# A change to a kernel

A Trainium2 kernel in raw Bass. Each change is traced through the code before it is run; then its result is given, and at the end why.

## The inputs

From the reference program:

~~~python
D_MODEL = 1024
BATCH = 1
SEQ = 512
DEPTH = 2
MEM_LEN = 256
SB_HEADS = 8
SB_HEAD_DIM = 64
SB_WIDTH = SB_HEADS * SB_HEAD_DIM
SB_BLOCK = 128
GDN_HEADS = 4
GDN_HEAD_DIM = 128
GDN_WIDTH = GDN_HEADS * GDN_HEAD_DIM
GDN_CHUNK = 64
CONV_WIDTH = 4
MIX_WIDTH = SB_WIDTH + GDN_WIDTH
OFF_SB = 3 * SB_WIDTH
OFF_GQKV = OFF_SB + 3 * GDN_WIDTH
OFF_GZ = OFF_GQKV + GDN_WIDTH
OFF_GA = OFF_GZ + GDN_HEADS
N_IN = OFF_GA + GDN_HEADS
XATTN_HEADS = 4
XATTN_HEAD_DIM = D_MODEL // XATTN_HEADS
D_FF = 2816
RMS_EPS = 1e-6
L2_EPS = 1e-6
F32 = jnp.float32
HEAD_DIM = 64
D_MIX = D_MODEL
N_HEADS_FOX = D_MIX // (2 * HEAD_DIM)
N_HEADS_DIL = D_MIX // (2 * HEAD_DIM)
D_FOX = N_HEADS_FOX * HEAD_DIM
D_DIL = N_HEADS_DIL * HEAD_DIM
N_IN_2 = 4 * D_FOX + N_HEADS_FOX + 4 * D_DIL
PLE_DIM = 256
ROPE_THETA = 500000.0
ROPE_DIM = HEAD_DIM // 4
DILATED_PATTERNS = ((128, 1), (512, 4), (2048, 16))
BLOCK = 128
EPS = 1e-6
NEG = -1e30
FORGET_BIAS_INIT = 3.0
_drawn_inputs = setup_inputs
def setup_inputs(seed=0):
    out = dict(first_inputs(seed))
    for name, value in second_inputs(seed + 1).items():
        if name != "x":
            out[name + "_2"] = value
    return out
def setup_inputs(seed=0):
    import zlib
    import numpy as np
    out = dict(_drawn_inputs(seed))
    spreads = {}
    factors = {'ffn1_norm': 4.939,
     'sb_out_norm': 4.295,
     'gdn_out_norm': 6.884,
     'xattn_norm': 8.0,
     'mem_norm': 8.0,
     'ffn2_norm': 7.545,
     'final_norm': 3.119,
     'norm_g_2': 3.229,
     'b_f_2': 47.808,
     'qk_norm_g_2': 5.925,
     'ple_norm_g_2': 12.395}
    for name, (base, spread) in spreads.items():
        noise = np.random.default_rng([zlib.crc32(name.encode()), seed]).standard_normal(out[name].shape)
        drawn = base * np.exp(spread * noise) if base else spread * noise
        out[name] = jnp.asarray(drawn.astype(out[name].dtype))
    for name, factor in factors.items():
        out[name] = (out[name] * factor).astype(out[name].dtype)
    return out
~~~

## The kernel

This version passes the check below. Parts that the changes do not touch are left out, as marked.

~~~python
import numpy as np
import concourse.bass as bass
from concourse import mybir
F32 = mybir.dt.float32
F32R = mybir.dt.float32r
I32 = mybir.dt.int32
ALU = mybir.AluOpType
ACT = mybir.ActivationFunctionType
AX = mybir.AxisListType
P = 128
D = 1024
S = 512
# ... lines 13 to 15 left out
TB = S // P
# ... lines 17 to 22 left out
SB_HEADS, SB_DIM = 8, 64
GD_HEADS, GD_DIM = 4, 128
# ... lines 25 to 27 left out
LEVELS = 7
HALF = P // 2
# ... lines 30 to 40 left out
    at, off = {}, 0
    for name, n in parts:
        at[name] = (off, n)
# ... lines 44 to 57 left out
        at, n = CON[name]
# ... lines 59 to 70 left out
        at = CON["levels"][0] + n * HALF
        c[:, at:at + HALF] = (i // (2 * b) == j // (2 * b)) & (i // b % 2 == 1) & (j // b % 2 == 0)
    at = CON["levels"][0] + (LEVELS - 1) * HALF
    c[:, at:at + HALF] = i == j
    half = ROPE_DIM // 2
# ... lines 76 to 92 left out
        at = CON["dilated"][0] + (TB - 1 - n) * P
# ... lines 94 to 97 left out
class Signal:
    def __init__(self, k, name, count):
        self.sem, self.base = k.semaphore(name), k.claim(name, count)
    def at(self, n):
        return self.sem, self.base + n
class Chain:
    def __init__(self, eng, signal, n=0):
# ... lines 105 to 123 left out
class Kernel:
    RAWS, HIGHS, BANKS = 3, 2, 4
    PARTS = (4, 2)
    def __init__(self, nc, slabs):
# ... lines 128 to 131 left out
        keep = self.keep
# ... lines 133 to 135 left out
        raw = self.top
        self.raw = keep("slab_raw", [P, self.RAWS, SLAB])
# ... lines 138 to 145 left out
        self.ones = keep("ones", [P, P])
        self.fin = keep("final_gain", [P, KC])
        self.fold = keep("final_and_next_gain", [P, KC])
        self.sumsq_at = self.top
# ... lines 150 to 155 left out
        self.ps = nc.alloc_psum_tensor("banks", [P, 8, S], F32)
# ... lines 157 to 165 left out
        self.sums = nc.alloc_semaphore("sums_added")
# ... lines 167 to 182 left out
    def semaphore(self, name):
# ... lines 184 to 198 left out
    def at(self, name, shape, offset, dt=F32):
        return self.nc.alloc_sbuf_tensor_at(name, shape, dt, offset=offset)
    def scratch(self, name, shape, offset, dt=F32):
        return self.at(name, shape, self.region + offset, dt)
    def keep(self, name, shape, dt=F32):
# ... lines 204 to 207 left out
        at = self.counts.get(what, 0)
        self.counts[what] = at + n
        return at
    def c(self, name, lo=0, n=None):
        at, size = CON[name]
        return self.con[:, at + lo:at + lo + (size - lo if n is None else n)]
# ... lines 214 to 217 left out
    def first_load(self, sp, q):
        part, a, b = self.first_parts(0)[q]
        t = slice(a * 2 * P, b * 2 * P)
        sp.dma_start(self.raw[:, 0, t], self.slabs[self.order[0][0]][:, t]).then_inc(self.x_in[a], 16)
    def first_high(self, act, g, q):
        part, a, b = self.first_parts(g)[q]
# ... lines 224 to 227 left out
    def first_low(self, dve, g, q):
        part, a, b = self.first_parts(g)[q]
# ... lines 230 to 234 left out
        for part, a, b in self.first_parts(g):
# ... lines 236 to 266 left out
        ins = self.nc.vector.tensor_tensor(self.wl[:, g % self.RAWS, t], self.raw[:, g % self.RAWS, t],
                                           self.wh[:, g % self.HIGHS, t].bitcast(F32), ALU.subtract)
# ... lines 269 to 271 left out
        return lambda at, n=P: (self.wh[:, g % self.HIGHS, at:at + n], self.wl[:, g % self.RAWS, at:at + n])
# ... lines 273 to 290 left out
def run(k, stages):
    with k.nc.Block() as block:
        @block.sync
        def _(sp):
            for st in stages:
                st.sync(sp)
        @block.gpsimd
        def _(pool):
            for st in stages:
                st.gpsimd(pool)
        @block.scalar
        def _(act):
            for st in stages:
                st.scalar(act)
        @block.vector
        def _(dve):
            for st in stages:
                st.vector(dve)
        @block.tensor
        def _(pe):
            for st in stages:
                st.tensor(pe)
# ... lines 313 to 361 left out
        mm = nc.tensor.matmul(k.ps[:, 7, :], k.ones[:], k.sumsq[:], start=True, stop=True)
# ... lines 363 to 402 left out
class FoldedX(NextX):
# ... lines 404 to 408 left out
    def scalar(self, act, c):
# ... lines 410 to 413 left out
        k.nc.scalar.activation(self.sum2[:] if c == 0 else self.sq2[:, c % 2, :], k.h[:, c, :], ACT.Square,
                               scale=k.fin[:, c:c + 1]).then_inc(self.squared.sem, 1)
# ... lines 416 to 429 left out
        self.first, self.logs = k.sq[:, 0, :], k.sq[:, 1, :]
# ... lines 431 to 452 left out
        nc.scalar.activation(self.first, self.logs, ACT.Exp, scale=-0.5).then_inc(self.scaled.sem, 1)
# ... lines 454 to 464 left out
        for n, (a, logs) in enumerate(((k.rstd, self.logs), (k.rcol, self.col_logs[:]))):
# ... lines 466 to 476 left out
    def __init__(self, slabs, at, width, moving, evac, kind="pair", extra=None, before=None):
        self.slabs, self.at, self.width, self.moving, self.evac = slabs, at, width, moving, evac
        self.kind, self.extra, self.before = kind, extra, before
class Job:
    def __init__(self, n, sem, value):
        self.n, self.bank, self.sem, self.value = n, n % Kernel.BANKS, sem, value
# ... lines 483 to 599 left out
        for tb in range(blocks):
# ... lines 601 to 612 left out
        for tb, job in enumerate(jobs):
# ... lines 614 to 627 left out
        job, half = self.jobs[s + 1 - i % 2][0], FC // 2
# ... lines 629 to 670 left out
        self.dest, self.rows, self.cols, self.scale, self.then = dest, rows, cols, scale, then
# ... lines 672 to 677 left out
        to, of = self.dest[:, 2 * i + n, 0:self.cols], k.ps[:, jobs[n].bank, 0:self.cols]
# ... lines 679 to 688 left out
        of = k.ps[:, jobs[n].bank, :].rearrange("p (t c) -> p t c", c=2 * P)
        to = self.dest[:, 2 * n:2 * n + 2, i * 2 * P:(i + 1) * 2 * P]
        r = self.columns[:, 2 * n:2 * n + 2].unsqueeze(2).broadcast_to([P, 2, 2 * P])
        ins = k.nc.vector.tensor_tensor(to, of, r, ALU.mult)
# ... lines 693 to 697 left out
        to = self.dest[:, n, i // 2 * S:(i // 2 + 1) * S]
# ... lines 699 to 702 left out
        self.scale, self.next_x = scale, next_x
# ... lines 704 to 721 left out
        to = (self.silu, self.hid)[n][:, i % 2, :]
# ... lines 723 to 869 left out
        for half in range(2):
# ... lines 871 to 875 left out
    at, n = PAR1[name]
    return k.par1[:, l, at:at + n]
def par2(k, l, name):
    at, n = PAR2[name]
    return k.par2[:, l, at:at + n]
class HeadNorm(Side):
# ... lines 882 to 912 left out
    def turns(self, p):
        return sum(1 for q in range(p + 1) if self.jobs[q // self.PAIRS][3] is not None)
    def scalar(self, act, s):
        nc, ps = self.k.nc, self.k.ps
        for p, t, a, job in self.turned(s, 3):
# ... lines 918 to 920 left out
            nc.scalar.activation(self.turn_hi[:], a, ACT.Copy).then_inc(self.turn_hi_ready.sem, 1)
        for p, a, job, is_q in self.due(s, 1):
# ... lines 923 to 929 left out
            nc.scalar.activation(self.sq_hi[:], self.buf(p), ACT.Copy).then_inc(self.hi_ready.sem, 1)
        for p, a, job, is_q in self.due(s, 2):
# ... lines 932 to 936 left out
            nc.scalar.activation(self.buf(p), self.buf(p), ACT.Exp, scale=-0.5).then_inc(self.rstd_ready.sem, 1)
    def tensor(self, pe, s):
        nc, ps = self.k.nc, self.k.ps
# ... lines 940 to 972 left out
        nc, ps = self.k.nc, self.k.ps
# ... lines 974 to 991 left out
class TokenProducts(Side):
# ... lines 993 to 1000 left out
        self.weights_ready = Signal(k, "tokenproducts_weights_ready", 1)
# ... lines 1002 to 1008 left out
    def vector(self, dve, s):
        nc = self.k.nc
        if s == 0:
            dve.wait_ge(*self.zeroed.at(1))
            nc.vector.tensor_tensor(self.scaled[:, :, 0:8], self.w, self.gain[:, 0:KC].unsqueeze(2).broadcast_to([P, KC, 8]),
                                    ALU.mult).then_inc(self.weights_ready.sem, 1)
# ... lines 1015 to 1021 left out
    def tensor(self, pe, s):
        k, nc = self.k, self.k.nc
        if s == 2:
            pe.wait_ge(*self.weights_ready.at(1))
# ... lines 1026 to 1037 left out
class ForgetGates(Side):
# ... lines 1039 to 1044 left out
        self.logs = Signal(k, "forgetgates_logs", 2)
        self.soft_ready = Signal(k, "forgetgates_soft_ready", 1)
        self.rows_ready = Signal(k, "forgetgates_rows_ready", 1)
        self.chained = Signal(k, "forgetgates_chained", 7)
    def scalar(self, act, s):
        nc, e = self.k.nc, self.e
        if s == 5:
            act.wait_ge(*self.prepared.at(1))
            nc.scalar.activation(e[:], e[:], ACT.Exp).then_inc(self.logs.sem, 1)
            act.wait_ge(*self.logs.at(1))
            nc.scalar.activation(e[:], e[:], ACT.Ln, bias=1.0).then_inc(self.logs.sem, 1)
    def vector(self, dve, s):
        k, nc, H = self.k, self.k.nc, HEADS2
        a, e = self.y[:, :, 0:H], self.e
        if s == 5:
            chain = Chain(dve, self.chained)
            bias = self.b_f.unsqueeze(1).broadcast_to([P, TB, H])
# ... lines 1062 to 1066 left out
        elif s == 6:
            chain = Chain(dve, self.chained, 3)
            dve.wait_ge(*self.logs.at(2))
            chain(nc.vector.tensor_tensor(a, a, e[:], ALU.max))
            copies = self.y[:].rearrange("p t (g n) -> p t g n", n=32)[:, :, 1:4, 0:H]
            nc.vector.tensor_copy(copies, a.unsqueeze(2).broadcast_to([P, TB, 3, H])).then_inc(self.soft_ready.sem, 1)
        elif s == 7:
            chain = Chain(dve, self.chained, 4)
            sums = k.ps[:, 6, :]
# ... lines 1076 to 1082 left out
    def tensor(self, pe, s):
        if s == 7:
            pe.wait_ge(*self.soft_ready.at(1))
# ... lines 1086 to 1090 left out
class SplitInput(Side):
    def __init__(self, k, src, hi, lo, buf, after):
        self.k, self.src, self.hi, self.lo, self.buf, self.after = k, src, hi, lo, buf, after
        self.landed = Signal(k, "splitinput_landed", 16)
        self.hi_ready = Signal(k, "splitinput_hi_ready", 1)
    def sync(self, sp):
        sp.wait_ge(*self.after)
        sp.dma_start(self.buf[:], self.src).then_inc(self.landed.sem, 16)
    def scalar(self, act, s):
        if s == 1:
            act.wait_ge(*self.landed.at(16))
            self.k.nc.scalar.activation(self.hi[:], self.buf[:], ACT.Copy).then_inc(self.hi_ready.sem, 1)
# ... lines 1103 to 1106 left out
Z_COLS = 1280
KEY_AT = ({0: 0, 1: 512, 3: 896, 2: 1024}, {2: 1280, 0: 1536, 1: 2048, 3: 2432})
ITEMS = (("o", 0), ("q", 0), ("q", 1), ("q", 2), ("q", 3), ("o", 1), ("k", 0), ("k", 1), ("k", 2), ("k", 3),
            ("o", 2), ("o", 3))
UNITS = TB * GD_HEADS
# ... lines 1112 to 1124 left out
        self.clamped = Signal(k, "gate_clamped", 1)
        self.rated = Signal(k, "gate_exp", 2)
        self.soft = Signal(k, "gate_log", 1)
        self.g_ready = Signal(k, "gate_g", 1)
        self.sums = Signal(k, "gate_sums", 1)
        self.gc_kept = Signal(k, "gate_gc", 1)
        self.kend_sum = Signal(k, "gate_kend", 1)
        self.exps = Signal(k, "gate_exps", 2)
# ... lines 1133 to 1135 left out
class Mixer(Stage):
    PAIRS = SB_HEADS // 2
    BATCH = ((), (0,), (1, 2, 3, 4, 5), (6, 7, 8, 9, 10))
    def __init__(self, k, l, x, qk, v, raw, z, ab, tokens, memT, gain, kt):
        self.k, self.l, self.x, self.qk, self.v, self.raw, self.z, self.tokens = k, l, x, qk, v, raw, z, tokens
        self.memT, self.mem_gain = memT, gain
        at = hbm(STREAM1, l * SLABS1, "gdn")
        k.order += [(hbm(STREAM1, l * SLABS1, "sb_v") + 1, SLAB)] + [(at + s, SLAB) for s in range(SB_HEADS)]
        k.order.append((hbm(STREAM1, l * SLABS1, "xa_k"), SLAB))
        self.g0 = k.claim("slab", 2 + SB_HEADS) + 1
# ... lines 1146 to 1148 left out
        assert k.BANKS == 4 and self.v_ready[1] % 4 == 0
        self.kt = kt
# ... lines 1151 to 1164 stand in the diff
        self.dec, self.egrow, self.lt, self.kb, self.kbg, self.kend = (
            big(n, at) for n, at in (("decay", 33664), ("exp_g_row", 41856), ("l_transposed", 50048),
# ... lines 1167 to 1176 left out
        self.mem_lo = k.scratch("memory_lo", [P, KC, M], 16384, F32R)
        self.mem_hi = k.scratch("memory_hi", [P, KC, M], 0, F32R)
# ... lines 1179 to 1192 stand in the diff
        self.hi_ready, self.lo_ready = signal("mixed_hi", 4), signal("mixed_lo", 4)
        self.grow_ready, self.brow_ready = signal("gd_grow", TB), signal("gd_brow", TB)
        self.egrow_done, self.diff_done, self.dec_exp = signal("gd_egrow", TB), signal("gd_diff", TB), signal("gd_dec_exp", TB)
        self.dec_masked, self.qdec = signal("gd_dec_masked", TB), signal("gd_qdec", TB)
        self.kb_ready, self.turned, self.kept = signal("gd_kb", TB), signal("gd_turned", TB), signal("gd_kept", TB)
        self.vb_kept, self.kq_ready = signal("gd_vb_kept", TB), signal("gd_kq", TB)
        self.products, self.lt_ready = signal("gd_products", TB), signal("gd_lt", TB)
        self.dec_ready, self.dt_chain, self.dt_ready = signal("gd_qkt", TB), signal("gd_level0", TB), signal("gd_dt", TB)
        self.levels = [1 << n for n in range(1, LEVELS - 1)]
        steps = 2 * len(self.levels) + 2
        self.lm_ready, self.d_ready = signal("inv_masked", 2 * len(self.levels)), signal("gd_d", TB + 2 * len(self.levels))
        self.m1_ready, self.m1_copied = signal("inv_m1", steps), signal("gd_d_turned", steps)
# ... lines 1205 to 1217 left out
    def heads(self, base, c):
        return self.raw[:, base:base + GD_HEADS, c * P:(c + 1) * P]
    def item(self, j):
        kind, n = ITEMS[j]
        data = self.o[:, n, :] if kind == "o" else self.raw[:, (0 if kind == "q" else 4) + n, :]
        batch = [b.index(j) for b in self.BATCH if j in b]
        return data, self.squares[:, j % 6, :], self.k.ps[:, 3 + batch[0] if batch else 3, :]
    def head(self, a, c):
# ... lines 1226 to 1231 stand in the diff
            k.load(sp, self.g0 + s + 3)
        sp.wait_ge(*self.turned.at(TB))
        sp.dma_start(self.mem[:], self.memT.rearrange("(c p) s -> p c s", p=P)).then_inc(self.mem_landed.sem, 16)
# ... lines 1235 to 1247 stand in the diff
            nc.gpsimd.tensor_tensor(e, q, e, ALU.mult).then_inc(self.qdec.sem, 1)
            if c == TB - 1:
                self.pool_masks(pool, 0, 0)
            pool.wait_ge(*self.dec_exp.at(c + 1))
            for h in range(GD_HEADS):
                d = self.dec[:, c * GD_HEADS + h, :]
                ins = nc.gpsimd.affine_select(out=d, in_=d, compare_op=ALU.is_ge, fill=0.0, base=0,
                                              pattern=[[1, P]], channel_multiplier=-1)
            ins.then_inc(self.dec_masked.sem, 1)
        level = self.mask(1).unsqueeze(1).broadcast_to([P, GD_HEADS, HALF])
# ... lines 1258 to 1300 left out
    def tensor(self, pe):
        k, nc, ps = self.k, self.k.nc, self.k.ps
        qk, v, g = self.qk, self.v, self.gates
        sc = self.scores()
        xh, xl = self.x
        def scores(p):
# ... lines 1307 to 1334 stand in the diff
            else:
                pe.wait_ge(*self.o_copied.at(p))
            for b in range(TB):
                n = S - b * P
                for c in range(2):
                    at = KEY_AT[c][b]
                    mm = nc.tensor.matmul(ps[64 * c:64 * c + 64, 2, b * P:S],
                                          v[:, b, (2 * p + c) * SB_DIM:(2 * p + c + 1) * SB_DIM],
                                          self.prob[:, at:at + n], start=b == 0, stop=b == TB - 1,
                                          skip_group_check=True)
            mm.then_inc(self.o_ready.sem, 1)
        def slab(s, a, b):
            w = k.weights(self.g0 + s)
            for n in range(a, b):
                c, i = divmod(n, KC)
                mm = k.products(ps[:, c, :], w((i * 2 + c) * P), (xh[:, i, :], xl[:, i, :]), i == 0, i == KC - 1)
            return mm
# ... lines 1352 to 1376 left out
        for p in range(self.PAIRS):
            slab_ready(2 * p)
            if p == 0:
                pe.wait_ge(k.bank_free, self.banks_ready[1])
                slab(0, 8, 16)
                pe.wait_ge(k.bank_free, self.v_ready[1])
# ... lines 1383 to 1390 stand in the diff
                nc.tensor.matmul(ps[:, 2, UNITS:2 * UNITS], k.ones[:], g.g[:], start=True, stop=True) \
# ... lines 1392 to 1401 stand in the diff
                scores(p + 1)
# ... lines 1403 to 1412 left out
    def base(self, c):
        b = 4 * ((c + 1) % 2)
        return b, b + 1, b + 2, b + 3
    def tensor_rows(self, pe, c):
# ... lines 1417 to 1421 left out
        elif c == 1:
            pe.wait_ge(*self.banks_free.at(SB_HEADS))
# ... lines 1424 to 1430 left out
        if c >= 2:
            pe.wait_ge(*self.kept.at(c - 1))
# ... lines 1433 to 1439 left out
    def tensor_queries(self, pe, c):
        if c:
            pe.wait_ge(*(self.lt_ready, self.vb_kept, self.kept)[c - 1].at(TB))
# ... lines 1443 to 1452 left out
            nc.tensor.transpose(self.bank(grow)[:, h, :], self.heads(4, c)[:, h, :], k.c("ident"))
        pe.wait_ge(*self.kb_ready.at(c + 1))
        for h in range(GD_HEADS):
            mm = nc.tensor.transpose(self.bank(brow)[:, h, :], self.heads(8, c)[:, h, :], k.c("ident"))
# ... lines 1457 to 1463 left out
    def tensor_product(self, pe, n, g):
        nc = self.k.nc
        if n == 0:
            pe.wait_ge(*(self.kept, self.vb_kept)[g].at(3))
# ... lines 1468 to 1478 left out
    def tensor_change(self, pe, n, g):
# ... lines 1480 to 1483 left out
        for u in range(8 * g, 8 * g + 8):
            for r in range(2):
                rows = self.rows(r)
                mm = nc.tensor.matmul(self.change_bank(g)[rows, u - 8 * g, :], self.m1[rows, u, :],
                                      self.odd(self.dh[rows, u:u + 1, :], n), start=True, stop=True,
                                      skip_group_check=True)
# ... lines 1490 to 1515 left out
    def tensor_solve(self, pe, c):
        nc, H = self.k.nc, GD_HEADS
# ... lines 1518 to 1541 left out
    def tensor_scan(self, pe):
        k, nc, H = self.k, self.k.nc, GD_HEADS
# ... lines 1544 to 1553 left out
        for c in range(TB):
            if c >= 1:
# ... lines 1556 to 1562 left out
                if c == 1:
                    pe.wait_ge(*self.mem_split.at(1))
                    pe.wait_ge(k.split_done, self.g0 + SB_HEADS + 1)
# ... lines 1566 to 1577 left out
            for h in range(H):
                u = c * H + h
# ... lines 1580 to 1582 left out
                mm = nc.tensor.matmul(self.bank(6 + c % 2)[:, h, :], self.vn[:, c % 2, h, :], self.dec[:, u, :],
                                      start=c == 0, stop=True)
# ... lines 1585 to 1605 stand in the diff
            if j >= 6:
                act.wait_ge(*self.normed.at(j - 5))
            if kind == "o":
                act.wait_ge(*self.o_copied.at(n + 1))
# ... lines 1610 to 1612 left out
        def log(j):
# ... lines 1614 to 1616 left out
            nc.scalar.activation(sq, bank, ACT.Ln, scale=w, bias=v * EPS).then_inc(self.logged.sem, 1)
        def root(j):
# ... lines 1619 to 1647 stand in the diff
                nc.scalar.activation(g.bg[:], k.ps[:, 2, 0:UNITS], ACT.Exp).then_inc(g.exps.sem, 1)
                nc.scalar.activation(g.egl[:], k.ps[:, 2, UNITS:2 * UNITS], ACT.Exp).then_inc(g.exps.sem, 1)
                nc.scalar.activation(g.kend[:], g.kend[:], ACT.Exp).then_inc(g.kend_ready.sem, 1)
# ... lines 1651 to 1654 left out
            if p >= 1:
                for c in range(4 * p - 4, 4 * p):
                    act.wait_ge(*self.conv_ready.at(c + 1))
                    nc.scalar.activation(raw[:, c, :], self.acc[c % 4], ACT.Silu).then_inc(self.conv_silu.sem, 1)
            if p == 1:
                nc.scalar.activation(g.beta[:].rearrange("p (t n) -> p t n", n=GD_HEADS), g.ab[:, :, GD_HEADS:8],
                                     ACT.Sigmoid).then_inc(g.beta_ready.sem, 1)
# ... lines 1662 to 1676 left out
        for n in range(last):
# ... lines 1678 to 1688 left out
            for c in range(KC)[4 * n - 4:4 * n] if n in (1, 2) else ():
                ins = nc.scalar.activation(self.mem_hi[:, c, :], self.mem[:, c, :], ACT.Copy,
                                           scale=self.mem_gain[:, c:c + 1])
# ... lines 1692 to 1694 left out
        for c in range(TB):
            act.wait_ge(*self.w_ready.at(c + 1))
            nc.scalar.activation(self.of(self.kbg, c), self.bank(c), ACT.Copy).then_inc(self.w_copied.sem, 1)
# ... lines 1698 to 1702 left out
    def scalar_rows(self, act, c):
# ... lines 1704 to 1706 left out
        nc.scalar.activation(self.of(self.egrow, c), self.bank(grow), ACT.Exp).then_inc(self.egrow_done.sem, 1)
    def scalar_decay(self, act, c):
        nc = self.k.nc
        act.wait_ge(*self.diff_done.at(c + 1))
        nc.scalar.activation(self.of(self.dec, c), self.of(self.dec, c), ACT.Exp).then_inc(self.dec_exp.sem, 1)
    def scalar_keep(self, act, c, part):
# ... lines 1713 to 1716 left out
        to, col = (self.kend, g.kend) if part else (self.kbg, g.bg)
        for h in range(GD_HEADS):
            u = c * GD_HEADS + h
            ins = nc.scalar.activation(to[:, u, :], self.bank(self.base(c)[0])[:, h, :], ACT.Copy, scale=col[:, u:u + 1])
        if part:
            ins.then_inc(self.kept.sem, 1)
    def scalar_product(self, act, n, g):
        act.wait_ge(*self.m1_ready.at(self.step(n, g)))
        self.k.nc.scalar.activation(self.m1[:, self.group(g), :], self.product_bank(g), ACT.Copy) \
            .then_inc(self.m1_copied.sem, 1)
    def scalar_last_product(self, act, g):
        act.wait_ge(*self.m1_ready.at(self.step(len(self.levels), g)))
        self.k.nc.scalar.activation(self.m1[HALF:P, self.group(g), :], self.last_banks(g)[0], ACT.Copy) \
# ... lines 1730 to 1759 stand in the diff
            else:
                dve.wait_ge(k.half_done, self.v_half)
            of = ps[:, 2 - 2 * n, :].rearrange("p (t c) -> p t c", c=2 * P)
            r = k.rcol[:, 2 * n:2 * n + 2].unsqueeze(2).broadcast_to([P, 2, 2 * P])
            nc.vector.tensor_tensor(self.v[:, 2 * n:2 * n + 2, 2 * P:4 * P], of, r, ALU.mult).then_inc(k.bank_free, 1)
        def evacuate(s):
            dve.wait_ge(k.slab_used, self.g0 + s + 1)
            if s == SB_HEADS - 1:
                dve.wait_ge(*self.conv_silu.at(12))
            to = raw[:, 2 * s:2 * s + 2, :] if s < 6 else self.z[:, 2 * s - 12:2 * s - 10, :]
# ... lines 1770 to 1798 left out
        def copy_out(p):
            dve.wait_ge(*self.o_ready.at(p + 1))
            nc.vector.tensor_copy(self.o[:, p, :], ps[:, 2, :]).then_inc(self.o_copied.sem, 1)
        chain = Chain(dve, g.chained)
        bias = par1(k, self.l, "dt_bias").unsqueeze(1).broadcast_to([P, TB, GD_HEADS])
        dve.wait_ge(*self.tokens.copied.at(1))
# ... lines 1805 to 1811 stand in the diff
            else:
                v_out(0)
                dve.wait_ge(*g.soft.at(1))
                chain(nc.vector.tensor_tensor(g.y[:], g.y[:], g.e[:], ALU.max))
                chain(nc.vector.tensor_scalar(g.y[:], g.y[:], -1.0, None, ALU.mult))
# ... lines 1817 to 1823 stand in the diff
            evacuate(2 * p)
            k.low(dve, self.g0 + 2 * p + 2)
            if p == 0:
                dve.wait_ge(*g.sums.at(1))
                nc.vector.tensor_copy(g.gsum[:], ps[:, 2, 0:UNITS]).then_inc(g.gc_kept.sem, 1)
# ... lines 1829 to 1835 stand in the diff
            if p == 2:
                dve.wait_ge(*g.exps.at(2))
# ... lines 1838 to 1840 left out
        evacuate(SB_HEADS - 1)
# ... lines 1842 to 1886 left out
        ins = self.k.nc.vector.scalar_tensor_tensor(out=self.mem_lo[:, c, :], in0=self.mem[:, c, :],
                                                    scalar=self.mem_gain[:, c:c + 1],
                                                    in1=self.mem_hi[:, c, :].bitcast(F32),
                                                    op0=ALU.mult, op1=ALU.subtract)
# ... lines 1891 to 1912 left out
    def vector_lower(self, dve, c):
# ... lines 1914 to 1917 left out
        if c == 0:
            dve.wait_ge(*self.o_ready.at(self.PAIRS))
# ... lines 1920 to 1932 left out
    def vector_unit(self, dve, c):
        ident, dh = self.mask(LEVELS - 1).unsqueeze(1).broadcast_to([P, GD_HEADS, HALF]), self.of(self.dh, c)
        dve.wait_ge(*self.dt_chain.at(c + 1))
        self.k.nc.vector.tensor_tensor(dh, ident, dh, ALU.subtract).then_inc(self.dt_ready.sem, 1)
# ... lines 1937 to 1960 left out
    def vector_scan(self, dve):
        nc, H, g = self.k.nc, GD_HEADS, self.gates
# ... lines 1963 to 1996 left out
class GdnNorm(Side):
# ... lines 1998 to 2007 left out
    def scalar(self, act, s):
# ... lines 2009 to 2025 left out
        elif s == 2:
# ... lines 2027 to 2030 left out
            nc.scalar.activation(self.last_sq, self.last_sq, ACT.Exp, scale=-0.5).then_inc(self.rstd_ready.sem, 1)
        elif s == 5:
            for c in range(4):
                act.wait_ge(*self.gated.at(c + 1))
                nc.scalar.activation(self.x[0][:, 4 + c, :], self.y[:, c, :], ACT.Copy).then_inc(self.hi_ready.sem, 1)
        elif s == 4:
            act.wait_ge(*self.mixer.normed.at(12))
            for c in range(4):
                nc.scalar.activation(self.x[0][:, c, :], self.mixer.o[:, c, :], ACT.Copy).then_inc(self.mixer.hi_ready.sem, 1)
# ... lines 2040 to 2050 left out
    def vector(self, dve, s):
# ... lines 2052 to 2067 left out
        elif s == 6:
            for c in range(4):
                dve.wait_ge(*self.hi_ready.at(c + 1))
                nc.vector.tensor_tensor(self.x[1][:, 4 + c, :], self.y[:, c, :], self.x[0][:, 4 + c, :].bitcast(F32),
                                        ALU.subtract).then_inc(self.lo_ready.sem, 1)
        elif s == 5:
            for c in range(4):
                dve.wait_ge(*self.mixer.hi_ready.at(c + 1))
                nc.vector.tensor_tensor(self.x[1][:, c, :], self.mixer.o[:, c, :], self.x[0][:, c, :].bitcast(F32),
                                        ALU.subtract).then_inc(self.mixer.lo_ready.sem, 1)
# ... lines 2078 to 2122 left out
class CrossAttend(Stage):
    TURNED = 6
    def __init__(self, k, slabs, x, queries, to, at, q, kt, v):
        self.k, self.x, self.queries, self.to, self.q, self.kt, self.v = k, x, queries, to, q, kt, v
# ... lines 2127 to 2135 left out
        self.prob = k.scratch("weights", [P, B, M], at)
# ... lines 2137 to 2140 left out
        self.z_ready, self.max_ready, self.neg_ready = (Signal(k, f"attend_{n}", 16) for n in ("z", "max", "neg"))
        self.exp_done, self.inv_ready, self.p_ready = (Signal(k, f"attend_{n}", 16) for n in ("exp", "inv", "p"))
        self.t_ready = Signal(k, "attend_turned_a", 16)
        self.pt_first, self.pt_rest = Signal(k, "attend_pt_first", 4), Signal(k, "attend_pt_a", 4)
        self.o_ready = Signal(k, "attend_o", 4)
# ... lines 2146 to 2159 left out
    def tensor(self, pe):
        k, nc, ps = self.k, self.k.nc, self.k.ps
        xh, xl, _ = self.x
        def scores(h):
            pe.wait_ge(k.bank_free, self.queries_of(h))
            for u in range(TB * h, TB * h + TB):
                if u >= TB:
                    pe.wait_ge(*self.exp_done.at(u - 3))
                if h == 1 and u % TB == 2:
                    pe.wait_ge(k.bank_free, self.queries_of(2))
                tb = u % TB
                for c in range(2):
                    mm = nc.tensor.matmul(self.scores_of(u), self.q[:, 2 * h + c, tb * P:(tb + 1) * P],
                                          self.kt[:, 2 * h + c, :], start=c == 0, stop=c == 1)
                mm.then_inc(self.z_ready.sem, 1)
        def slab(s):
            pe.wait_ge(k.split_done, self.g0 + s + 1)
            w = k.weights(self.g0 + s)
            for c, job in enumerate(self.jobs[s]):
                pe.wait_ge(k.bank_free, job.n - k.BANKS + 1)
                for i in range(KC):
                    mm = k.products(ps[:, job.bank, :], w((i * 2 + c) * P), (xh[:, i, :], xl[:, i, :]),
                                    i == 0, i == KC - 1)
                mm.then_inc(job.sem, 1)
# ... lines 2184 to 2228 left out
    def scalar(self, act):
        k, nc, ps = self.k, self.k.nc, self.k.ps
# ... lines 2231 to 2236 left out
        def scale(u):
# ... lines 2238 to 2271 left out
        k, nc, ps = self.k, self.k.nc, self.k.ps
# ... lines 2273 to 2333 left out
class AttendPairs(Stage):
    TURNED = 4
    OUT = 6
    UNITS = 3
# ... lines 2338 to 2340 left out
        self.k, self.to, self.scores, self.bias, self.value, self.table, self.gate = k, to, scores, bias, value, table, gate
        self.before, self.heads, self.gates, self.n, self.x = before, heads, gates, len(before.slabs), to
        before.split_later = True
        self.ident = k.c("ident")
# ... lines 2345 to 2352 left out
        self.prob = k.scratch("weights", [P, 2 * sum(self.WIDTH)], at)
# ... lines 2354 to 2356 left out
        self.z_ready = Signal(k, "attend_z", 24)
        self.neg_ready = Signal(k, "attend_neg", 48)
        self.exp_done = Signal(k, "attend_exp", 48)
# ... lines 2360 to 2375 left out
    def kept(self, u, r):
        return self.pt[:, 2 * (u % 2) + r, :].rearrange("p (c t) -> p c t", c=2)[:, :, 0:self.WIDTH[u % self.UNITS] // 2]
# ... lines 2378 to 2386 left out
        at = 2 * sum(self.WIDTH[:n]) + c * self.WIDTH[n]
        return self.prob[:, at:at + self.WIDTH[n]]
    def blocks(self, u):
        at = 0
        for tb in self.BLOCKS[u % self.UNITS]:
# ... lines 2392 to 2398 left out
    def tensor(self, pe):
        k, nc = self.k, self.k.nc
        units, pairs = HEADS2 * self.UNITS, HEADS2
# ... lines 2402 to 2485 left out
    def scalar(self, act):
        k, nc = self.k, self.k.nc
        xh, xl = self.to
        y, units, pairs = k.sq, HEADS2 * self.UNITS, HEADS2
# ... lines 2490 to 2497 left out
        def keep(u):
# ... lines 2499 to 2526 left out
    def vector(self, dve):
        k, nc, ps = self.k, self.k.nc, self.k.ps
        xh, xl = self.to
        y, units, pairs = k.sq, HEADS2 * self.UNITS, HEADS2
# ... lines 2531 to 2552 left out
        def keep(u):
# ... lines 2554 to 2594 left out
class RopeTables(Side):
# ... lines 2596 to 2601 left out
        self.turns = k.scratch("turns", [P, S], at + 4096)
# ... lines 2603 to 2610 left out
    def vector(self, dve, s):
        nc, ang, turns, cos = self.k.nc, self.ang, self.turns, self.cos
# ... lines 2613 to 2652 left out
        for at in (0, 64):
            half = slice(at, at + 64)
            chain(nc.vector.tensor_tensor(self.pick[half], k.c("ident", at, HEADS2)[half],
                                          k.c("ident", at + 32, HEADS2)[half], ALU.add))
# ... lines 2657 to 2659 left out
class Ffn(Stage):
    PLAIN, HALF, BLOCK, COLS = 6, FC // 2, KC // 2, S // 2
    UNITS, LAST = 7, FC + KC
# ... lines 2663 to 2718 left out
    def highs(self, s, at, n):
        group = self.group(s)
        if group == 0:
            a = self.high_slots[:, at:at + n, :]
        elif group == 1:
            a = self.spare[F32R][:, 8 + at:8 + at + n, :]
        else:
            a = self.free[F32R][:, at:at + n, :]
        return a.rearrange("p n c -> p (n c)")
    def sums(self, s, dt):
        group = self.group(s)
        if group == 2:
            return self.norm_area[dt][:]
        return self.spare[dt][:, 3 * group:3 * group + 3, :]
# ... lines 2733 to 3052 left out
    def at(self, name):
        return hbm(STREAM1, self.l * SLABS1, name)
# ... lines 3055 to 3094 left out
class SecondLayer:
# ... lines 3096 to 3106 left out
    def at(self, name):
        return hbm(STREAM2, DEPTH * SLABS1 + self.l * SLABS2, name)
# ... lines 3109 to 3130 left out
    def mix(self):
        k, H, tables = self.k, HEADS2, self.tables
        def of(p, fox, dil):
            return (fox, p) if p < H // 2 else (dil, p - H // 2)
        def scores(out, p, tb, c, first):
            qk, i = of(p, self.fox_qk, self.dil_qk)
            half = slice(64 * c, 64 * c + 64)
            return k.nc.tensor.matmul(out, qk[half, i, tb * P:(tb + 1) * P], qk[half, 4 + i, 0:(tb + 1) * P],
                                      start=first, stop=False, skip_group_check=True)
# ... lines 3140 to 3144 left out
        def bias(out, p, n, c):
# ... lines 3146 to 3206 left out
def lay_out(i):
# ... lines 3208 to 3213 left out
    def fill(to, table, name, a):
# ... lines 3215 to 3268 left out
~~~

## The check

Each version is built for the chip and then run in the instruction-level simulator with its race detector on. The run must end, and the outputs must be finite and agree with the reference within bounds. A version can fail by a data race, a semaphore race, a deadlock, NaN or inf, wrong values, a read of memory that it has not written, or a refusal by the build. The simulator fills memory that was never written with NaN and refuses most reads of bytes that still belong to an earlier tile.

## Change 1, to the kernel above

~~~diff
--- before.py
+++ after.py
@@ -1151,14 +1151,11 @@
         self.fill_jobs = [Job(k.claim("job"), k.half_done, k.claim("half") + 1),
                           Job(k.claim("job"), k.slab_used, self.g0 + SB_HEADS + 1)]
         self.gates = Gates(k, l, ab)
-        self.soft = k.scratch("sb_softplus", [P, 2 * Z_COLS], 58240)
-        self.soft_lo = k.scratch("sb_softplus_lo", [P, 2 * Z_COLS], 58240, F32R)
-        self.soft_hi = k.scratch("sb_softplus_hi", [P, 2 * Z_COLS], 68480, F32R)
+        self.keep = k.scratch("sb_kept", [P, 2 * Z_COLS], 58240)
         self.prob = k.scratch("sb_weights", [P, 2 * Z_COLS], 68480)
         self.squares = k.scratch("head_squares", [P, 6, S], 78720)
         self.o = k.scratch("sb_out", [P, SB_HEADS // 2, S], 91008)
-        self.tail, self.full = (k.at(f"sb_minus_{n}", [P, P], k.sumsq_at + at, F32R)
-                                for n, at in (("tail", 0), ("ones", 512)))
+        self.ident, self.after = (k.at(f"sb_{n}", [P, P], k.sumsq_at + at, F32R) for n, at in (("identity", 0), ("after", 512)))
         self.acc = k.sq[:, 0, :], k.sq[:, 1, :], z[:, 2, :], z[:, 3, :]
         def big(name, at):
             return k.scratch(name, [P, UNITS, P], at)
@@ -1179,14 +1176,13 @@
         def signal(name, count):
             return Signal(k, name, count)
         H, pairs = SB_HEADS, self.PAIRS
-        self.z_ready, self.clamped, self.exp_done = signal("sb_z", pairs), signal("sb_clamped", H), signal("sb_exp", H)
+        self.z_ready, self.kept_each, self.beta_each = signal("sb_z", pairs), signal("sb_exp", H), signal("sb_log", H)
         self.half_done = signal("sb_bank_half", pairs)
-        self.log_ready, self.soft_ready = signal("sb_log", H), signal("sb_soft", 5 * H)
-        self.sums_ready, self.weights_ready = signal("sb_sums", pairs), signal("sb_weights", H)
-        self.masked, self.o_ready, self.o_copied = signal("sb_masked", 4 * H), signal("sb_o", pairs), signal("sb_o_copied", pairs)
+        self.kept_run, self.weights_ready = signal("sb_soft", H), signal("sb_weights", H)
+        self.weights_turned, self.turned_copied = signal("sb_sums", pairs), signal("sb_turned_copied", H)
+        self.o_ready, self.o_copied = signal("sb_o", pairs), signal("sb_o_copied", pairs)
         self.banks_free, self.conv_chain = signal("sb_banks_free", H), signal("conv_taps", 36)
         self.conv_ready, self.conv_silu = signal("conv_ready", 12), signal("conv_silu", 12)
-        self.soft_hi_ready, self.soft_lo_ready = signal("sb_soft_hi", H), signal("sb_soft_lo", H)
         self.signs = signal("sb_signs", 2)
         self.squared, self.summed, self.logged = signal("item_squared", 11), signal("item_summed", 11), signal("item_log", 11)
         self.rstd_ready, self.normed = signal("item_rstd", 11), signal("item_normed", 12)
@@ -1226,6 +1222,9 @@
         return a[:, c * Z_COLS:(c + 1) * Z_COLS]
     def scores(self):
         return self.k.ps[:, 3:8, :].rearrange("p a s -> p (a s)")
+    def key_columns(self, c, tb):
+        at = KEY_AT[c][TB - 1 - tb]
+        return slice(at, at + (tb + 1) * P)
     def sync(self, sp):
         k = self.k
         for s in range(-1, SB_HEADS):
@@ -1235,13 +1234,6 @@
         k.load(sp, self.g0 + SB_HEADS + 3)
     def gpsimd(self, pool):
         nc = self.k.nc
-        for h in range(SB_HEADS):
-            pool.wait_ge(*self.weights_ready.at(h + 1))
-            for b in range(TB):
-                at = KEY_AT[h % 2][b]
-                d = self.prob[:, at:at + P]
-                nc.gpsimd.affine_select(out=d, in_=d, compare_op=ALU.is_gt, fill=0.0, base=0,
-                                        pattern=[[1, P]], channel_multiplier=-1).then_inc(self.masked.sem, 1)
         for c in range(TB):
             q, e = self.heads(0, c), self.of(self.egrow, c)
             pool.wait_ge(*self.egrow_done.at(c + 1))
@@ -1307,28 +1299,32 @@
             order = ((0, 2), (1, 0), (0, 0), (1, 1), (0, 1), (1, 3), (0, 3), (1, 2))
             for c, b in order:
                 half = slice(64 * c, 64 * c + 64)
-                n, to = S - b * P, KEY_AT[c][b]
+                tb = TB - 1 - b
                 if (c, b) == (1, 2):
                     pe.wait_ge(*self.half_done.at(p + 1))
-                mm = nc.tensor.matmul(sc[:, to:to + n], qk[half, 4 + p, b * P:(b + 1) * P], qk[half, p, b * P:S],
+                mm = nc.tensor.matmul(sc[:, self.key_columns(c, tb)], qk[half, p, tb * P:(tb + 1) * P], qk[half, 4 + p, 0:(tb + 1) * P],
                                       start=(c, b) not in ((0, 3), (1, 3), (1, 2)), stop=False, skip_group_check=True)
                 if (c, b) == (0, 2):
                     mm.then_inc(self.half_done.sem, 1)
+            if p == 0:
+                pe.wait_ge(*self.signs.at(2))
+            for c in range(2):
+                for tb in range(TB):
+                    end = self.key_columns(c, tb).stop
+                    mm = nc.tensor.matmul(sc[:, end - P:end], self.ident[:], self.after[:], start=False, stop=True,
+                                          skip_group_check=True)
             mm.then_inc(self.z_ready.sem, 1)
-        def sums(p, c):
-            if p == 0 and c == 0:
-                pe.wait_ge(*self.signs.at(2))
-            pe.wait_ge(*self.soft_lo_ready.at(2 * p + c + 1))
-            for b in range(TB):
-                for j in range(b, TB):
-                    n, at = S - j * P, KEY_AT[c][j]
-                    to = KEY_AT[c][b] + (j - b) * P
-                    for part in (self.soft_hi, self.soft_lo):
-                        mm = nc.tensor.matmul(sc[:, to:to + n], (self.tail if j == b else self.full)[:],
-                                              part[:, at:at + n], start=False, stop=True, skip_group_check=True)
-            return mm
+        def turns(p):
+            pe.wait_ge(*self.weights_ready.at(2 * p + 2))
+            for c in range(2):
+                for tb in range(TB):
+                    at = self.key_columns(c, tb).start
+                    for b in range(tb + 1):
+                        to = KEY_AT[c][b] + (tb - b) * P
+                        mm = nc.tensor.transpose(sc[:, to:to + P], self.prob[:, at + b * P:at + (b + 1) * P], k.c("ident"))
+            mm.then_inc(self.weights_turned.sem, 1)
         def values(p):
-            pe.wait_ge(*self.masked.at(8 * (p + 1)))
+            pe.wait_ge(*self.turned_copied.at(2 * p + 2))
             if p == 0:
                 pe.wait_ge(*g.exps.at(2))
                 pe.wait_ge(*g.kend_sum.at(1))
@@ -1383,8 +1379,6 @@
                 slab(0, 0, 8).then_inc(k.slab_used, 1)
             else:
                 slab(2 * p, 0, 16).then_inc(k.slab_used, 1)
-            sums(p, 0)
-            sums(p, 1).then_inc(self.sums_ready.sem, 1)
             if p == 0:
                 pe.wait_ge(*g.g_ready.at(1))
                 nc.tensor.matmul(ps[:, 2, 0:UNITS], k.c("cumul", 0, P), g.g[:], start=True, stop=True)
@@ -1392,10 +1386,12 @@
                   .then_inc(g.sums.sem, 1)
             slab_ready(2 * p + 1)
             slab(2 * p + 1, 0, 5)
-            pe.wait_ge(*self.weights_ready.at(2 * p + 2))
+            turns(p)
+            slab(2 * p + 1, 5, 8)
+            pe.wait_ge(*self.turned_copied.at(2 * p + 2))
             for j in self.BATCH[p]:
                 sum_item(j)
-            slab(2 * p + 1, 5, 12)
+            slab(2 * p + 1, 8, 12)
             if self.BATCH[p]:
                 pe.wait_ge(*self.logged.at(self.BATCH[p][-1] + 1))
             if p + 1 < self.PAIRS:
@@ -1585,21 +1581,19 @@
             mm.then_inc(self.out_ready.sem, 1)
     def scalar(self, act):
         k, nc, g = self.k, self.k.nc, self.gates
-        soft, raw, sc = self.soft, self.raw, self.scores()
-        def exps(p):
+        raw, sc = self.raw, self.scores()
+        def kept(p):
+            act.wait_ge(*self.z_ready.at(p + 1))
             for c in range(2):
-                act.wait_ge(*self.clamped.at(2 * p + c + 1))
-                nc.scalar.activation(self.head(soft, c), self.head(soft, c), ACT.Exp).then_inc(self.exp_done.sem, 1)
-        def logs(p):
+                if p >= 1:
+                    act.wait_ge(*self.weights_ready.at(2 * p - 1 + c))
+                nc.scalar.activation(self.head(self.keep, c), self.head(sc, c), ACT.Sigmoid, scale=-1.0) \
+                  .then_inc(self.kept_each.sem, 1)
+        def betas(p):
+            if p >= 1:
+                act.wait_ge(*self.o_ready.at(p))
             for c in range(2):
-                act.wait_ge(*self.exp_done.at(2 * p + c + 1))
-                nc.scalar.activation(self.head(soft, c), self.head(soft, c), ACT.Ln, bias=1.0) \
-                  .then_inc(self.log_ready.sem, 1)
-        def highs(p):
-            for c in range(2):
-                act.wait_ge(*self.soft_ready.at(5 * (2 * p + c + 1)))
-                nc.scalar.activation(self.head(self.soft_hi, c), self.head(soft, c), ACT.Copy) \
-                  .then_inc(self.soft_hi_ready.sem, 1)
+                nc.scalar.activation(self.head(self.prob, c), self.head(sc, c), ACT.Sigmoid).then_inc(self.beta_each.sem, 1)
         def square(j):
             data, sq, bank = self.item(j)
             kind, n = ITEMS[j]
@@ -1619,29 +1613,25 @@
             data, sq, bank = self.item(j)
             act.wait_ge(*self.logged.at(j + 1))
             nc.scalar.activation(sq, sq, ACT.Exp, scale=-0.5).then_inc(self.rstd_ready.sem, 1)
-        for to, of in ((self.tail, "neg_tail"), (self.full, "neg_ones")):
-            nc.scalar.activation(to[:], k.c(of), ACT.Copy).then_inc(self.signs.sem, 1)
+        nc.scalar.activation(self.ident[:], k.c("ident"), ACT.Copy).then_inc(self.signs.sem, 1)
+        nc.scalar.activation(self.after[:], k.c("cumul", 0, P), ACT.Copy, scale=-1e30).then_inc(self.signs.sem, 1)
         nc.scalar.activation(g.rate[:], par1(k, self.l, "a_log"), ACT.Exp).then_inc(g.rated.sem, 1)
         act.wait_ge(*g.clamped.at(1))
         nc.scalar.activation(g.e[:], g.e[:], ACT.Exp).then_inc(g.rated.sem, 1)
+        act.wait_ge(*g.rated.at(2))
+        nc.scalar.activation(g.e[:], g.e[:], ACT.Ln, bias=1.0).then_inc(g.soft.sem, 1)
         for p in range(self.PAIRS):
-            exps(p)
-            if p == 0:
-                act.wait_ge(*g.rated.at(2))
-                nc.scalar.activation(g.e[:], g.e[:], ACT.Ln, bias=1.0).then_inc(g.soft.sem, 1)
-            logs(p)
+            kept(p)
+            betas(p)
             if p >= 1:
                 square(ITEMS.index(("o", p - 1)))
-                act.wait_ge(*self.o_ready.at(p))
-            highs(p)
             k.high(act, self.g0 + 2 * p + 1)
             if 2 <= p:
                 for n in range(4):
                     square(ITEMS.index(("qk"[p - 2], n)))
             k.high(act, self.g0 + 2 * p + 2)
-            act.wait_ge(*self.sums_ready.at(p + 1))
-            for c in range(2):
-                nc.scalar.activation(self.head(self.prob, c), self.head(sc, c), ACT.Exp).then_inc(self.weights_ready.sem, 1)
+            act.wait_ge(*self.weights_turned.at(p + 1))
+            nc.scalar.activation(self.head(self.prob, 0), self.head(sc, 0), ACT.Copy).then_inc(self.turned_copied.sem, 1)
             if p == 0:
                 act.wait_ge(*g.sums.at(1))
                 act.wait_ge(*g.kend_sum.at(1))
@@ -1730,30 +1720,27 @@
             .then_inc(self.m1_copied.sem, 1)
     def vector(self, dve):
         k, nc, g = self.k, self.k.nc, self.gates
-        soft, raw, ps, sc = self.soft, self.raw, self.k.ps, self.scores()
+        raw, ps, sc = self.raw, self.k.ps, self.scores()
         taps = par1(k, self.l, "conv")
         rstd2 = k.rstd[:].unsqueeze(1).broadcast_to([P, 2, S])
         sb_gain = par1(k, self.l, "sb_out_norm")
-        def clamp(p):
-            dve.wait_ge(*self.z_ready.at(p + 1))
+        def run(p):
             for c in range(2):
-                nc.vector.tensor_scalar(self.head(soft, c), self.head(sc, c), 40.0, None, ALU.min) \
-                  .then_inc(self.clamped.sem, 1)
-        def finish_soft(p):
+                dve.wait_ge(*self.kept_each.at(2 * p + c + 1))
+                for tb in range(TB):
+                    a = self.keep[:, self.key_columns(c, tb)][:, ::-1]
+                    ins = nc.vector.tensor_tensor_scan(a, a, k.ones[:, 0:1].broadcast_to([P, (tb + 1) * P]), 1.0,
+                                                       ALU.mult, ALU.min)
+                ins.then_inc(self.kept_run.sem, 1)
+        def weigh(p):
             for c in range(2):
-                h = 2 * p + c
-                dve.wait_ge(*self.log_ready.at(h + 1))
-                nc.vector.tensor_tensor(self.head(soft, c), self.head(soft, c), self.head(sc, c), ALU.max) \
-                  .then_inc(self.soft_ready.sem, 1)
-                dve.wait_ge(*self.soft_ready.at(5 * h + 1))
-                for b in range(TB):
-                    d = soft[:, KEY_AT[c][b]:KEY_AT[c][b] + P]
-                    nc.vector.tensor_tensor(d, d, k.c("strict"), ALU.mult).then_inc(self.soft_ready.sem, 1)
-            for c in range(2):
-                dve.wait_ge(*self.soft_hi_ready.at(2 * p + c + 1))
-                nc.vector.tensor_tensor(self.head(self.soft_lo, c), self.head(soft, c),
-                                        self.head(self.soft_hi, c).bitcast(F32), ALU.subtract) \
-                  .then_inc(self.soft_lo_ready.sem, 1)
+                dve.wait_ge(*self.beta_each.at(2 * p + c + 1))
+                dve.wait_ge(*self.kept_run.at(2 * p + c + 1))
+                w, later = self.head(self.prob, c)[:, 0:Z_COLS - 1], self.head(self.keep, c)[:, 1:Z_COLS]
+                nc.vector.tensor_tensor(w, w, later, ALU.mult).then_inc(self.weights_ready.sem, 1)
+        def copy_turned(p):
+            dve.wait_ge(*self.weights_turned.at(p + 1))
+            nc.vector.tensor_copy(self.head(self.prob, 1), self.head(sc, 1)).then_inc(self.turned_copied.sem, 1)
         def v_out(n):
             if n:
                 dve.wait_ge(k.slab_used, self.g0)
@@ -1805,7 +1792,6 @@
         chain(nc.vector.tensor_tensor(g.y[:], g.ab[:, :, 0:GD_HEADS], bias, ALU.add))
         nc.vector.tensor_scalar(g.e[:], g.y[:], 40.0, None, ALU.min).then_inc(g.clamped.sem, 1)
         for p in range(self.PAIRS):
-            clamp(p)
             if p >= 1:
                 evacuate(2 * p - 1)
                 copy_out(p - 1)
@@ -1817,7 +1803,8 @@
                 rate = g.rate[:].unsqueeze(1).broadcast_to([P, TB, GD_HEADS])
                 nc.vector.tensor_tensor(g.g[:].rearrange("p (t n) -> p t n", n=GD_HEADS), g.y[:], rate, ALU.mult) \
                   .then_inc(g.g_ready.sem, 1)
-            finish_soft(p)
+            run(p)
+            weigh(p)
             if p == 0:
                 v_out(1)
             k.low(dve, self.g0 + 2 * p + 1)
@@ -1829,7 +1816,8 @@
                 dve.wait_ge(*g.gc_kept.at(1))
                 nc.vector.tensor_tensor(g.kend[:], ps[:, 2, UNITS:2 * UNITS], g.gsum[:], ALU.subtract) \
                   .then_inc(g.kend_sum.sem, 1)
-            else:
+            copy_turned(p)
+            if p >= 1:
                 convolve(p)
             for j in self.BATCH[p]:
                 norm(j)
~~~

### Trace

**Step 1. The hunks.**
- Buffers: `soft`, `soft_lo` and `soft_hi` go. `keep` takes 58240..68480 and `prob` stays at 68480..78720. `ident` and `after` (F32R) take the two 512-byte places in the `sumsq` area.
- Signals: new `kept_each`, `beta_each`, `kept_run`, `weights_turned` (4) and `turned_copied` (8).
- `key_columns`: query block tb takes (tb+1)*128 columns at `KEY_AT[c][3-tb]`.
- Pool: the eight-head `affine_select` loop and its `weights_ready` waits go.
- PE: scores now have queries on partitions. A mask matmul is added, `sums` goes, `turns` transposes into banks 3..7, and `values` waits on `turned_copied`.
- ACT: two Sigmoids per head, then a Copy of head 0.
- DVE: `run` (reversed scan), `weigh`, and `copy_turned` for head 1.

**Step 2. Layout.** For c=0, tb=3 sits at 0..511, tb=2 at 512..895, tb=0 at 896..1023 and tb=1 at 1024..1279. For c=1, tb=1 sits at 1280..1535, tb=3 at 1536..2047, tb=2 at 2048..2431 and tb=0 at 2432..2559. Each range fits in one bank. Bank 5 (1024..1535) holds the end of head 0 and the start of head 1.

**Step 3. Are the accumulation bits right?** Bank 5 is started by (0,2), and (1,2) follows without start after `half_done`. Bank 4 is started by (0,1), with (0,3) unstarted; bank 7 by (1,1), with (1,3) unstarted. The mask writes `end - P:end` with `start=False` after those columns' bits are set, so it adds. The values (ident).T @ after give `after[query, key]`. `cumul` is the lhsT of a running sum, so it is 1 where key >= query. With scale -1e30 this masks the diagonal too, as the old `is_gt` did. `signs.at(2)` covers both ACT writes before the first use.

**Step 4. The arithmetic.** The old weight was exp(z_j minus the softplus sum from j to the query). That equals sigmoid(z_j) times the product of sigmoid(-z_m) over later m. Masked columns give keep = 1 and beta = 0. The scan runs over `[:, ::-1]` with `mult` from 1.0, and `min` against ones changes nothing. `weigh` multiplies column j by the kept product at j+1. At a segment's last column the factor comes from the next segment (511 takes 512), but beta is 0 there because key (tb+1)*128-1 is never before its query. Column 1279 is skipped, also with beta 0. The products are finite. How the builder treats the negative slice step is not shown.

**Step 5. Do the transposes land where `values` reads?** Source is start(tb)+b*128 and destination is `KEY_AT[c][b] + (tb-b)*128`. For c=0, tb=3, b=1: source 128, destination 768, which is query block 3 in the b=1 range 512..895. Ten blocks fill 1280 columns per head. Source and identity are both F32 and the output is fp32 PSUM, which is legal.

**Step 6. `keep` and `prob` reuse.** In `kept(p)`, ACT waits `weights_ready.at(2*p-1+c)`: for p=1 the values are 1 and 2, exactly `weigh(0)`'s increments. `betas(p)` waits `o_ready.at(p)`, after PE read the old `prob`. For p=0, could ACT overwrite something DVE still reads from an earlier stage? ACT has waited `g.clamped.at(1)`, a DVE increment of this stage placed after its earlier queue; `kept(0)` also has `z_ready.at(1)`. The DVE side is closed by that wait.

**Step 7. PE overwriting the scores.** `turns(p)` waits `weights_ready.at(2*p+2)`. Each such increment follows both `beta_each` and `kept_run`, hence both Sigmoid reads. `sum_item` and `scores(p+1)` follow `turned_copied.at(2*p+2)`, so both copies have finished before PE writes banks 3..7 again.

**Step 8. Semaphore counts.** `turned_copied` gets one ACT and one DVE increment per pair: 2, 4, 6, 8. Could ACT's second increment stand in for DVE's first? ACT's copy 1 needs `weights_turned.at(2)`, and PE reaches that only past `turned_copied.at(2)`. `weights_ready` has a single writer and ends at 8.

**Step 9. Deadlock.** At p=0, ACT issues `g.soft` before the loop, so DVE gets through its gate work to `g_ready`. PE increments `g.sums` before `turns(0)`. DVE does `kend_sum` before `copy_turned(0)`. ACT does `high(2p+2)` before its `weights_turned` wait, so DVE's `low` can finish. At p=3, `betas` needs `o_ready.at(3)`, given by `values(2)`, whose waits (6) are met by pair 2. No cycle appears in the printed lines.

**Step 10. The two copies out of PSUM.** ACT:
`act.wait_ge(*self.weights_turned.at(p + 1))`, then `activation(self.head(self.prob, 0), self.head(sc, 0), ACT.Copy)`.
DVE: `dve.wait_ge(*self.weights_turned.at(p + 1))`, then `tensor_copy(self.head(self.prob, 1), self.head(sc, 1))`.
ACT reads columns 0..1279, which are banks 3, 4 and 5 up to 1279. DVE reads 1280..2559, starting with the second half of bank 5. Both cover all 128 partitions. Is anything ordering them? Both leave on the same PE increment. ACT's preceding work is `high(2p+2)`, DVE's is `low(2p+2)` and, at p=0, the `kend` subtraction; neither waits for the other's copy. Their only shared counter, `turned_copied`, is waited on by PE alone. The Trainium skill's PSUM page ("PSUM bank collisions raise a hardware error") says ScalarE and VectorE must not access one bank and quadrant together, reads against reads and disjoint columns included.

**Step 11. Did the earlier form have this overlap?** DVE's `clamp` and `max` reads of `sc` came before `soft_ready`, and ACT's read of `sc` came after `sums_ready`, so they were ordered. In bank 2, ACT also waits `kend_sum` before its first read of columns 0..UNITS, although that value is only needed by the third Exp; this keeps the two engines apart. The new pair in bank 5 has no such wait, for every p from 0 to 3.

**Step 12. Remaining places.** The removed Pool waits guarded only `prob`, and Pool's next work starts at `egrow_done`. The Copy and scan operands start at partition 0. The `kb`, `kbg` and `kend` addresses are left out; ACT's later writes follow `weights_turned.at(4)`, after the last `keep` read.

**Step 13. Weighing.** Arithmetic, reuse and progress all close. What stands is the unordered ACT and DVE access to bank 5, met first at pair 0. The residual doubt is whether the detector counts two reads of disjoint columns as a bank conflict. The forecast is a PSUM bank conflict reported as a data race.

Verdict before the run: it fails with a data race (chance of passing: 36 in 100).

### Result

The version failed with a data race.

~~~text
PsumBankConflict: PSUM bank conflict (core 0): Activation READ(banks) and the earlier DVE READ(banks) both use PSUM bank 5, partitions 0-31, and nothing orders them: the earlier instruction is DVE instruction #336 and engine Activation is only synchronized with DVE instructions through #332.
Prior Instruction I-5726 : DVE TensorCopy wait:S[sb_sums]>=1 out=[dt.float32@sb_weights_142_set+1280:[[2560, 128], [1, 1280]]] in=[dt.float32@banks_set+2816:[[4096, 128], [1, 1280]]]  update:S[sb_turned_copied]++1
Current Instruction I-1691 : ACT Activation wait:S[sb_sums]>=1 out=[dt.float32@sb_weights_142_set:[[2560, 128], [1, 1280]]] in=[dt.float32@banks_set+1536:[[4096, 128], [1, 1280]], 0, 1, 0] func=ActivationFunctionType.Copy  update:S[sb_turned_copied]++1
  Fil
~~~

## Trying a fix

Step 10 found it: the earlier read, DVE #336, is `copy_turned` on `sb_weights` +1280. The current Activation read is the head 0 Copy. Both wait `sb_sums` >= 1 and meet in bank 5. A repair can order these copies; ACT can count DVE's existing `turned_copied` increment.

~~~diff
--- before.py
+++ after.py
@@ -1632,4 +1632,5 @@
             k.high(act, self.g0 + 2 * p + 2)
             act.wait_ge(*self.weights_turned.at(p + 1))
+            act.wait_ge(*self.turned_copied.at(2 * p + 1))
             nc.scalar.activation(self.head(self.prob, 0), self.head(sc, 0), ACT.Copy).then_inc(self.turned_copied.sem, 1)
             if p == 0:
~~~

Before ACT's copy of pair p, ACT has given only p increments, so the count 2p+1 requires DVE's copy of that pair. ACT's own increment then makes 2p+2 for PE. DVE reaches `copy_turned(p)` after `high(2p+2)` and `g.sums`, neither of which follows the new wait, so no deadlock cycle shows. The remaining risk is a fault the first one hid: the reversed scan's values, the large mask, or buffer reuse in left-out lines. Chance of passing: 80 in 100.

The patched version passed the check.

The patched version passes, which confirms that ordering the two copies removes the bank conflict and that no second fault lay behind it in the simulator; the patched version was not run on a chip. The patch cures the fault. It gives up the overlap of the two whole copies, though only bank 5 is shared. Making DVE wait for ACT's copy instead is another place, not proven by a run.

## Why change 1 failed

The rule is in the Trainium skill's PSUM page: ScalarE and VectorE may not use one bank and quadrant at once, even for two reads of disjoint columns. Before the change, the chain through `soft_ready` and `sums_ready` put DVE's reads of `sc` ahead of ACT's.

A chip is harmed when both engines are reading bank 5 at the same time. DVE reads it in the first 256 of its 1280 columns and ACT in the last 256 of its own, so a start together need not collide; a DVE start somewhat later than ACT's can, and no wait rules that out. The skill page reports ScalarE-read against VectorE-read on one bank and quadrant raising `PSUM_COLLISION`, ending with status 1004, with mostly wrong data in the readers. This kernel on a chip: not run.

The trace in hindsight. The forecast before the run was right, and steps 10 and 11 decided it. The result settles the doubt in step 13: the checker does count two reads of disjoint columns as a conflict.

The pass of the patched version supports steps 3 to 9 in the simulator, including the negative slice step that step 4 left open. Step 8's count also carries the repair: `turned_copied` stands at 2p when pair p's copies begin, so 2p+1 can come only from DVE while ACT waits.

Step 3 inferred the contents of `cumul`, which is left out. Step 9 relied on PE and DVE lines partly left out, and step 12 left the `kb`, `kbg` and `kend` addresses open.

To carry over. When ScalarE and VectorE both use PSUM in the same 32-partition quadrants, reading or writing, convert each column range to banks of 512 fp32 and check that no bank holds columns of both or that waits order the two accesses; a cut by logical unit, such as 1280 columns per head, can leave both engines in one bank.
